# A change to a kernel

A Trainium2 kernel in raw Bass. Each change is traced through the code before it is run; then its result is given, and at the end why.

## The inputs

From the reference program:

~~~python
D_MODEL = 1024
BATCH = 1
SEQ = 256
DEPTH = 2
GRID_W = 64
CTX_LEN = 256
FNET_GROUPS = 4
FNET_GROUP_DIM = 128
FNET_WIDTH = FNET_GROUPS * FNET_GROUP_DIM
NA_HEADS = 8
NA_HEAD_DIM = 64
NA_WIDTH = NA_HEADS * NA_HEAD_DIM
NA_KH = 8
NA_KW = 16
NA_SCALE = NA_HEAD_DIM ** -0.5
MLA_HEADS = 8
MLA_Q_LORA = 256
MLA_KV_LORA = 128
MLA_NOPE_DIM = 64
MLA_ROPE_DIM = 32
MLA_V_DIM = 64
MLA_WIDTH = MLA_HEADS * MLA_V_DIM
MLA_SCALE = (MLA_NOPE_DIM + MLA_ROPE_DIM) ** -0.5
ATTN_BLOCK = 128
ROPE_BASE = 10000.0
N_BRANCH = 3
BRANCH_DIM = 512
FFN_HIDDEN = -(-8 * D_MODEL // (3 * 256)) * 256
NORM_EPS = 1e-5
DEEPNORM_ALPHA = (2 * DEPTH) ** 0.25
DEEPNORM_BETA = (8 * DEPTH) ** -0.25
IN_SIZES = (FNET_WIDTH, NA_WIDTH, NA_WIDTH, NA_WIDTH, MLA_Q_LORA, MLA_KV_LORA, MLA_ROPE_DIM, N_BRANCH * D_MODEL)
IN_DIM = int(sum(IN_SIZES))
IN_OFFSETS = [int(v) for v in np.cumsum(IN_SIZES)[:-1]]
N_MIXERS = 2
N_LAYERS_A = (DEPTH + N_MIXERS - 1) // N_MIXERS
LRU_WIDTH = D_MODEL
def setup_inputs(seed=0):
    out = dict(first_inputs(seed))
    for name, value in second_inputs(seed + 1).items():
        if name != "x":
            out[name + "_2"] = value
    return out
def setup_inputs(seed=0):
    import zlib
    import numpy as np
    out = dict(_drawn_inputs(seed))
    spreads = {}
    factors = {'c_ctx': 3.597,
     'b_mod': 3.173,
     'mla_q_norm_g': 8.0,
     'mla_kv_norm_g': 8.0,
     'w_qr': 4.685,
     'na_rpb': 8.0,
     'norm_mix_g_2': 3.459,
     'lru_b_y_2': 8.0,
     'lru_b_in_2': 6.433,
     'lru_conv_b_2': 5.9,
     'lru_b_a_2': 8.0,
     'lru_b_x_2': 8.0,
     'lru_b_out_2': 22.759,
     'norm_ffn_g_2': 3.703,
     'pool_scale_2': 4.201}
    for name, (base, spread) in spreads.items():
        noise = np.random.default_rng([zlib.crc32(name.encode()), seed]).standard_normal(out[name].shape)
        drawn = base * np.exp(spread * noise) if base else spread * noise
        out[name] = jnp.asarray(drawn.astype(out[name].dtype))
    for name, factor in factors.items():
        out[name] = (out[name] * factor).astype(out[name].dtype)
    return out
~~~

## The kernel

This version passes the check below. Parts that the changes do not touch are left out, as marked.

~~~python
from contextlib import ExitStack
import numpy as np
import concourse.bass as bass
from concourse import mybir
F32 = mybir.dt.float32
F32R = mybir.dt.float32r
ALU = mybir.AluOpType
ACT = mybir.ActivationFunctionType
AX = mybir.AxisListType
P = 128
D = 1024
KT = D // P
SEQ = 256
CTX = 256
TOK = SEQ + CTX
# ... lines 16 to 26 left out
C_ID, C_COS, C_SIN, C_WIN, C_ROT, C_SEL = 0, 128, 384, 640, 704, 736
C_KEEP = 768
# ... lines 29 to 44 left out
def constants():
# ... lines 46 to 50 left out
    for half in range(2):
# ... lines 52 to 61 left out
    t[:, C_SEL:C_SEL + 32] = np.tile(np.eye(32), (4, 1))
# ... lines 63 to 69 left out
    for half in range(2):
        rows = slice(half * P, half * P + P)
        at = C_DFT + 256 + half * SEQ
# ... lines 73 to 77 left out
        for half in range(2):
# ... lines 79 to 87 left out
class Counts:
    def __init__(self, eng, sems, own, dry=False):
        self.eng, self.sems, self.names, self.dry = eng, sems, own, dry
        self.start = {n: 0 for n in sems}
        self.count = {n: 0 for n in own}
        self.turn, self.stride = None, {}
        self.bank = {}
    def s(self, name):
        return self.start[name]
    def value(self, name, value):
        if self.turn is not None and self.stride.get(name):
            assert value > 0, (name, value)
            return self.turn * self.stride[name] + value
        assert value > 0 or self.dry, (name, value)
        return value
    def at(self, name, further=0):
        return self.value(name, self.start[name] + further)
    def own(self, name):
        return self.value(name, self.count[name])
    def up(self, name, by=1):
        assert name in self.names, name
        self.count[name] += by
        return self.sems[name]
OWN = {
    "sp": ["pair0_loaded", "pair1_loaded", "tokens_loaded", "vectors_loaded", "chunk0_loaded", "chunk1_loaded",
           "chunk2_loaded", "chunk3_loaded", "side_loaded", "out_done"],
    "act": ["weight_high", "act_read", "act_done", "x_normed", "modulated", "root_done",
# ... lines 115 to 121 stand in the diff
           "values_done", "features_done", "tokens_done", "squares_summed", "qkv_done", "rotary_done", "x_turned",
           "vectors_turned"],
    "pool": ["pool_done", "gated_done", "square_added"],
}
def build(nc, A, out, const):
    stack = ExitStack()
    offset = [16512]
    def sb(name, shape, dt=F32, at=None):
        size = 4
        for s in shape[1:]:
            size *= s
        if at is None:
            at = offset[0]
            offset[0] += (size + 31) // 32 * 32
        assert at + size <= 229344, (name, at + size)
        return nc.alloc_sbuf_tensor_at(name, list(shape), dt, offset=at)
    X = sb("X", [P, KT, TOK])
# ... lines 139 to 141 left out
    AL = sb("AL", [P, KT, TOK], F32R)
    SH = sb("SH", [P, 4, KT, P], F32R)
    SL = sb("SL", [P, 4, KT, P], F32R)
    RAW = [sb(f"RAW{p}", [P, KT, 2 * P]) for p in range(2)]
    SIDE = sb("SIDE", [P, KT, 512])
    YH_AT = offset[0]
    YH = sb("YH", [P, 4, TOK], F32R)
    YL = sb("YL", [P, 4, TOK], F32R)
    MACC = sb("MACC", [P, KT, TOK])
    VEC = sb("VEC", [P, 4, P])
    MODT = sb("MODT", [P, 4, 48, 3])
    CC = sb("CC", [P, KT, 32])
    CON = sb("CON", [P, C_KEEP])
    ONES = sb("ONES", [P, P])
# ... lines 156 to 161 stand in the diff
    FT = reg("FT", 0, [P, 4, TOK])
    U = reg("U", 2048, [P, 2, 4, 256])
    DFT = reg("DFT", 4096, [P, 1280])
    NQ = reg("NQ", 0, [P, 4, TOK])
    NK = reg("NK", 2048, [P, 4, TOK])
    NV = reg("NV", 4096, [P, 4, 512])
    BIAS = reg("BIAS", 6144, [P, HEADS, 6, GRID_W])
    RPB = reg("RPB", 10240, [P, HEADS, RPB_RUN])
    Q96 = reg("Q96", 0, [P, HEADS, TOK])
    K96 = reg("K96", 4096, [P, HEADS, TOK])
    MV = reg("MV", 8192, [P, 4, 512])
    SQ3 = reg("SQ3", 8192, [P, 3, TOK])
    RT = reg("RT", 9728, [P, 2, TOK])
    CQ = reg("CQ", 11264, [P, 2, TOK])
    CKV = reg("CKV", 12288, [P, TOK])
    KR = reg("KR", 12800, [P, TOK])
    ROPET = reg("ROPET", 10240, [P, 2, 256])
    PR = reg("PR", 10240, [P, 2, TOK])
    PTS = [reg("PTS", 11264, [P, 2, 4, 256]),
           SIDE[:, 0:4, :].rearrange("p a b -> p (a b)").rearrange("p (i j q) -> p i j q", i=2, j=4)]
    GATE = reg("GATE", 11264, [P, 4, TOK])
# ... lines 183 to 188 left out
    SQR = reg("SQR", 11264, [P, 2, TOK])
    MU = reg("MU", 11776, [P, TOK])
    RSTD = reg("RSTD", 12288, [P, TOK])
    VAR = reg("VAR", 12800, [P, TOK])
    NT = reg("NT", 0, [P, 2, TOK])
    A32 = reg("A32", 1024, [P, 2, TOK])
    XIN = nc.alloc_sbuf_tensor_at("XIN", [P, 4, D], F32, offset=16512 + 16384 * 5 + 16384 * 3)
    EARLY1, EARLY2, EARLY3 = (sb(f"EARLY{j + 1}", [P, KT, 512], at=at)
                              for j, at in enumerate((AH_AT, AL_AT, YH_AT)))
    VROWS = reg("VROWS", 8192, [P, 4, P])
# ... lines 199 to 204 left out
    MIX, BT = (MACC[:, 4 * j:4 * j + 4, :].rearrange("p g (t n) -> p g t n", t=2) for j in range(2))
# ... lines 206 to 208 left out
    PS = [stack.enter_context(nc.psum_tensor(f"ps{b}", [P, 512], F32)) for b in range(8)]
    sem = {n: stack.enter_context(nc.semaphore(n)) for names in OWN.values() for n in names}
    Y8H, Y8L = (y[:, :, :].rearrange("p a b -> p (a b)").rearrange("p (k n) -> p k n", k=KT) for y in (YH, YL))
    IDENT = CON[:, C_ID:C_ID + P]
# ... lines 213 to 217 left out
    place, tile_, row_ = {}, 0, 0
# ... lines 219 to 221 left out
        place[name] = (tile_, row_)
# ... lines 223 to 226 left out
    def mod(mat, chunk, v, k=None):
# ... lines 228 to 231 left out
    bmod = [("b_mod", 0), ("b_mod", 48), ("b_mod_2", 0), ("b_mod_2", 48)]
    def rows(w):
        return w.rearrange("(k p) n -> p k n", p=P)
    def gather_flipped(e):
        blocks = MODROW[:, :].rearrange("p (q a r) -> p q a r", q=4, a=4)
        for a in range(4):
            ins = e.matmul(PS[5][32 * a:32 * a + 32, 0:12], CON[:, C_SEL:C_SEL + 32], blocks[:, :, a, 0:3],
                           start=True, stop=True)
        return ins
    class Side:
        def __init__(self, mat, chunk, per_turn=0):
            self.mat, self.chunk, self.per_turn = mat, chunk, per_turn
        def at(self, K):
            return self.chunk if not self.per_turn or K.turn is None else K.turn * self.per_turn + self.chunk
# ... lines 246 to 251 stand in the diff
                e.wait_ge(sem["values_done"], K.at("values_done"))
            src = rows(wmod[self.mat])
# ... lines 254 to 259 stand in the diff
                e.wait_ge(sem["side_added"], K.at("side_added", j))
            for b in (4, 5):
                reader, count = K.bank[b]
                e.wait_ge(sem[reader], K.value(reader, count))
            for k in range(KT):
                g = k % 4
                ins = e.matmul(PS[4][32 * g:32 * g + 32, :], CC[:, k, :], SIDE[:, k, :], start=k < 4, stop=k >= 4)
            ins.then_inc(K.up("side_rows"), 1)
        def flip(self, e, K, j):
            e.wait_ge(sem["side_rows"], K.at("side_rows", j + 1))
            e.transpose(MODROW[:, :], PS[4][:, :]).then_inc(K.up("side_flipped"), 1)
        def pe_turn(self, e, K, j):
            e.wait_ge(sem["side_flipped"], K.at("side_flipped", j + 1))
            gather_flipped(e).then_inc(K.up("side_turned"), 1)
            for b in (4, 5):
                K.bank[b] = ("side_added", K.s("side_added") + j + 1)
        def dve(self, e, K, j):
            e.wait_ge(sem["side_turned"], K.at("side_turned", j + 1))
            c = self.at(K)
            name, first = bmod[self.mat]
            t, r = place[name]
            dyn = K.turn is not None and self.per_turn
            dst = MODT[:, self.mat, bass.ds(4 * c, 4), :] if dyn else MODT[:, self.mat, 4 * c:4 * c + 4, :]
            bias = VEC[:, t, bass.ds(4 * c + (r + first), 4)] if dyn else VEC[:, t, r + first + 4 * c:r + first + 4 * c + 4]
# ... lines 284 to 289 stand in the diff
        func = ACT.Copy
        offs = (0, P, 0, P)
        read = "aaaa"
        rhs = (AH, AL)
        tokens = (0, TOK)
        nxt = None
        loaded = False
        ready = None
        hold = False
        def __init__(self, w=None, cols=None, tokens=None, offs=None, rhs=None, rhs_count=KT, side=None, ready=None,
                     dst=None, func=None, scale=1.0, layer=0, col=0, h0=0, krow=0, kt=None, per_turn=0, tile0=0, b=0,
                     half=0, u=0, first=True, stats=None, mean=True, folded=False, prep=None,
                     by_k=False, late=0):
            self.w, self.cols, self.rhs_count, self.side, self.dst, self.scale = w, cols, rhs_count, side, dst, scale
            self.layer, self.col, self.h0, self.krow, self.per_turn, self.tile0 = layer, col, h0, krow, per_turn, tile0
# ... lines 305 to 321 left out
        def load(self, e, K):
            for p in range(2):
                if K.s("products"):
                    e.wait_ge(sem["weight_low"], K.at("weight_low", 2 * p - 6))
# ... lines 326 to 331 left out
        def split_dve(self, e, K, m):
# ... lines 333 to 335 left out
            e.tensor_tensor(SL[:, m, 0:kt, :], RAW[p][:, 0:kt, o:o + P], SH[:, m, 0:kt, :].bitcast(F32),
                            ALU.subtract).then_inc(K.up("weight_low"), 1)
        def order(self):
            first = 4 if self.by_k else 2 if self.late else 0
# ... lines 340 to 346 left out
        def pe(self, e, K):
# ... lines 348 to 350 left out
            for m, k in self.order():
# ... lines 352 to 356 left out
                if k == 0:
                    e.wait_ge(sem["weight_low"], K.at("weight_low", m - 3))
                    reader, count = K.bank[self.bank0 + m]
                    e.wait_ge(sem[reader], K.value(reader, count))
# ... lines 361 to 367 left out
                ins = e.matmul(ps, SL[:, m, k, :], xh, start=False, stop=k == self.kt - 1)
                if k == self.kt - 1:
                    ins.then_inc(K.up("products"), 1)
# ... lines 371 to 392 left out
        def dve(self, e, K):
            for m in range(4):
                if self.side and m == 0 and (self.by_k or self.hold):
                    self.side.flip(e, K, 0)
                if self.side and m == 3 and not (self.by_k or self.hold):
                    self.side.flip(e, K, 0)
                e.wait_ge(sem["products"], K.at("products", m + 1))
                self.read_dve(e, K, m)
                if m == 3 and self.side:
# ... lines 402 to 407 stand in the diff
            pass
        def read_dve(self, e, K, m):
            pass
    class First:
        def __init__(self, unit):
            self.unit = unit
            unit.loaded = True
        def sp(self, e, K):
            self.unit.load(e, K)
        def pe(self, e, K):
            pass
# ... lines 419 to 422 left out
        def dve(self, e, K):
            for m in range(4):
                self.unit.split_dve(e, K, m)
# ... lines 426 to 431 left out
    class Copied(Columns):
        read = "aaaa"
        def read_act(self, e, K, m):
            c0, c1 = self.wide(m)
            e.activation(self.dst(m), PS[m][:, 0:c1 - c0], self.func, scale=self.scale).then_inc(K.up("act_read"), 1)
# ... lines 437 to 444 left out
    class GeluLru(Gelu):
# ... lines 446 to 449 left out
        def act(self, e, K):
# ... lines 451 to 454 left out
            for k in range(KT):
                e.wait_ge(sem["one_minus_a2"], K.at("one_minus_a2", 4 * (k // 4) + 4))
# ... lines 457 to 464 left out
        def scan(self, e, K, half):
# ... lines 466 to 468 left out
            e.tensor_tensor(GI[:, t, :], GI[:, t, :], LT[:, t, :], ALU.mult).then_inc(K.up("dve_done"), 1)
            e.wait_ge(sem["dve_done"], K.own("dve_done"))
            for k in range(4 * half, 4 * half + 4):
                e.tensor_tensor_scan(XC[:, k, :], LA[:, k, :], GI[:, k, :], 0.0, ALU.mult, ALU.add) \
                    .then_inc(K.up("scanned"), 1)
        def dve(self, e, K):
            for half in range(2):
                t = slice(4 * half, 4 * half + 4)
                e.wait_ge(sem["decay_done"], K.at("decay_done", 4 * half + 4))
                e.tensor_tensor(XR[:, t, 0:SEQ], LA[:, t, :], LA[:, t, :], ALU.mult).then_inc(K.up("dve_done"), 1)
                e.wait_ge(sem["dve_done"], K.own("dve_done"))
                e.scalar_tensor_tensor(out=LT[:, t, :], in0=XR[:, t, 0:SEQ], scalar=1.0, in1=LT[:, t, :], op0=ALU.add,
                                       op1=ALU.mult).then_inc(K.up("one_minus_a2", 4), 4)
            for m in (0, 1):
                self.nxt.split_dve(e, K, m)
            self.scan(e, K, 0)
            for m in (2, 3):
                self.nxt.split_dve(e, K, m)
            self.scan(e, K, 1)
    class Values(Columns):
        read = "aaaa"
        hold = True
        def pe(self, e, K):
            for m in range(4):
                e.wait_ge(sem["weight_low"], K.at("weight_low", m - 3))
            for t in range(4):
                if t == 2 and self.side:
                    self.side.pe_rows(e, K, 0)
                reader, count = K.bank[t]
                e.wait_ge(sem[reader], K.value(reader, count))
                for k in range(KT):
# ... lines 500 to 502 left out
                    ins = e.matmul(PS[t][:, :], xl, SH[:, :, k, :], start=False, stop=k == KT - 1)
                ins.then_inc(K.up("products"), 1)
# ... lines 505 to 515 left out
    class Branch(Columns):
# ... lines 517 to 519 left out
        def read_dve(self, e, K, m):
# ... lines 521 to 524 left out
            if self.b == 0:
                e.tensor_tensor(acc, ps, gate, ALU.mult).then_inc(K.up("dve_read"), 1)
                return
            tmp = HT[:, m % 2, c0:c1]
            e.tensor_tensor(tmp, ps, gate, ALU.mult).then_inc(K.up("dve_read"), 1)
            e.wait_ge(sem["dve_read"], K.own("dve_read"))
            e.tensor_tensor(acc, acc, tmp, ALU.add).then_inc(K.up("dve_done"), 1)
            e.wait_ge(sem["dve_done"], K.own("dve_done"))
            if self.b == 2:
                e.tensor_copy(HH[:, i, c0:c1], acc).then_inc(K.up("dve_done"), 1)
                e.wait_ge(sem["dve_done"], K.own("dve_done"))
                e.tensor_tensor(HL[:, i, c0:c1], acc, HH[:, i, c0:c1].bitcast(F32), ALU.subtract) \
                    .then_inc(K.up("hidden_low"), 1)
    def stats_pool(e, K, first, tokens, mean):
        c0, c1 = tokens
        def total(t):
            e.wait_ge(sem["dve_read"], K.at("dve_read", t % 4 + 1))
# ... lines 542 to 545 left out
            e.tensor_tensor(S1[:, c0:c1], so_far, X[:, t, c0:c1], ALU.add).then_inc(K.up("pool_done"), 1)
        def add_square(t):
            e.wait_ge(sem["tile_squared"], K.at("tile_squared", t + 1 if first else t - 2))
            if t > 1:
                e.wait_ge(sem["square_added"], K.own("square_added"))
            e.tensor_tensor(S2[:, c0:c1], S2[:, c0:c1], SQR[:, t % 2, c0:c1], ALU.add).then_inc(K.up("square_added"), 1)
# ... lines 552 to 557 left out
    class Residual(Columns):
        read = "dddd"
        stats = True
        def read_dve(self, e, K, m):
# ... lines 562 to 565 left out
            for s, c in enumerate(range(c0, c1, SEQ)):
                ins = e.scalar_tensor_tensor(out=X[:, i, c:c + SEQ], in0=PS[m][:, c:c + SEQ], scalar=self.scale(s, i),
                                             in1=X[:, i, c:c + SEQ], op0=ALU.mult, op1=ALU.add)
                ins.then_inc(K.up("dve_read" if c + SEQ == c1 else "dve_done"), 1)
        def dve(self, e, K):
            if self.first and self.stats and K.turn is not None:
                e.wait_ge(sem["pool_done"], K.at("pool_done"))
                e.wait_ge(sem["tile_squared"], K.at("tile_squared"))
            if self.prep:
                self.prep(e, K)
            super().dve(e, K)
# ... lines 577 to 584 left out
            e.wait_ge(sem["dve_read"], K.at("dve_read", m))
# ... lines 586 to 601 left out
                e.wait_ge(sem["dve_read"], K.at("dve_read", m - 1))
# ... lines 603 to 610 left out
            e.tensor_tensor(HT[:, j, c0:c1], PS[m][:, 0:c1 - c0], SG[:, j, c0:c1], ALU.mult).then_inc(K.up("dve_read"), 1)
            e.wait_ge(sem["dve_read"], K.own("dve_read"))
            e.tensor_copy(HH[:, h, c0:c1], HT[:, j, c0:c1]).then_inc(K.up("dve_done"), 1)
            e.wait_ge(sem["dve_done"], K.own("dve_done"))
# ... lines 615 to 628 left out
            e.wait_ge(sem["dve_read"], K.own("dve_read"))
            e.tensor_copy(HH[:, h, 0:SEQ], ht).then_inc(K.up("dve_done"), 1)
            e.wait_ge(sem["dve_done"], K.own("dve_done"))
# ... lines 632 to 643 left out
    class Norm:
# ... lines 645 to 654 left out
        def pe(self, e, K):
# ... lines 656 to 659 left out
            if self.stats:
                c0, c1 = self.tokens
                reader, count = K.bank[6]
# ... lines 663 to 667 left out
        def pe_sums(self, e, K):
# ... lines 669 to 673 left out
                e.wait_ge(sem["dve_done"], K.at("dve_done"))
            for b in (6, 7):
                reader, count = K.bank[b]
# ... lines 677 to 680 left out
            ins = e.matmul(PS[7][:, 0:n], ONES[:, :], S2[:, c0:c1], start=True, stop=whole)
            if self.paired:
# ... lines 683 to 685 left out
                ins = e.matmul(PS[7][:, 0:n], ONES[:, :], SQR[:, 1, n:2 * n], start=False, stop=True)
# ... lines 687 to 703 left out
                e.tensor_scalar(MU[:, c0:c1], PS[6][:, 0:n], 1.0 / D, None, ALU.mult).then_inc(K.up("dve_done"), 1)
                e.wait_ge(sem["dve_done"], K.own("dve_done"))
                e.tensor_tensor(var, MU[:, c0:c1], MU[:, c0:c1], ALU.mult).then_inc(K.up("dve_done"), 1)
                e.wait_ge(sem["dve_done"], K.own("dve_done"))
                e.scalar_tensor_tensor(out=var, in0=PS[7][:, 0:n], scalar=1.0 / D, in1=var, op0=ALU.mult,
                                       op1=ALU.subtract).then_inc(K.up("dve_done"), 1)
                e.wait_ge(sem["dve_done"], K.own("dve_done"))
# ... lines 711 to 720 left out
        def dve(self, e, K):
            c0, c1 = self.tokens
            if self.prep:
                self.prep(e, K)
            if not self.split:
                self.dve_spread(e, K)
            e.wait_ge(sem["dve_done"], K.own("dve_done"))
            def centre(k):
                t = NT[:, k % 2, c0:c1]
                if k >= 2:
                    r = "x_normed" if self.write_x or self.to != "a" else "modulated"
                    e.wait_ge(sem[r], K.at(r, k - 1))
                if self.mean:
                    if k >= 2 or self.split:
                        e.tensor_tensor(t, X[:, k, c0:c1], MU[:, c0:c1], ALU.subtract).then_inc(K.up("dve_done"), 1)
                        e.wait_ge(sem["dve_done"], K.own("dve_done"))
                    e.tensor_tensor(t, t, RSTD[:, c0:c1], ALU.mult).then_inc(K.up("centred"), 1)
                else:
                    e.tensor_tensor(t, X[:, k, c0:c1], RSTD[:, c0:c1], ALU.mult).then_inc(K.up("centred"), 1)
            centre(0)
            for k in range(KT):
                if k + 1 < KT:
                    centre(k + 1)
                if self.to == "a":
                    e.wait_ge(sem["modulated"], K.at("modulated", k + 1))
                    a = A32[:, k % 2, c0:c1]
                    e.tensor_copy(AH[:, k, c0:c1], a).then_inc(K.up("dve_done"), 1)
                    e.wait_ge(sem["dve_done"], K.own("dve_done"))
                    e.tensor_tensor(AL[:, k, c0:c1], a, AH[:, k, c0:c1].bitcast(F32), ALU.subtract) \
                        .then_inc(K.up("input_low"), 1)
# ... lines 751 to 753 left out
                e.wait_ge(sem["dve_read"], K.at("dve_read"))
# ... lines 755 to 763 left out
                e.wait_ge(sem["centred"], K.at("centred", k + 1))
# ... lines 765 to 775 left out
                        e.wait_ge(sem["input_low"], K.at("input_low", k - 1))
# ... lines 777 to 800 left out
        def dve(self, e, K):
            self.norm.dve_spread(e, K)
# ... lines 803 to 808 left out
            e.wait_ge(sem["input_low"], K.at("input_low"))
# ... lines 810 to 817 left out
            e.wait_ge(sem["dve_read"], K.at("dve_read"))
# ... lines 819 to 893 left out
        def dve(self, e, K):
            for s in range(self.streams):
                for gp in range(2):
                    e.wait_ge(sem["branch_high"], K.at("branch_high", 2 * s + gp + 1))
                    y = slice(2 * gp, 2 * gp + 2), slice(s * SEQ, (s + 1) * SEQ)
                    e.tensor_tensor(YL[:, y[0], y[1]], PS[4 + gp][:, :].rearrange("p (g n) -> p g n", g=2),
                                    YH[:, y[0], y[1]].bitcast(F32), ALU.subtract).then_inc(K.up("branch_low"), 1)
# ... lines 901 to 904 left out
        def dve(self, e, K):
            e.wait_ge(sem["rpb_loaded"], K.at("rpb_loaded"))
            e.wait_ge(sem["act_read"], K.at("act_read"))
            for h in range(HEADS):
                base = RPB[:, h, 0:RPB_RUN]
                skew = bass.AP(base.tensor, base.offset + RPB_RUN - 1, [list(base.ap[0]), [-31, 6], [-1, GRID_W]])
                win = CON[:, C_WIN:C_WIN + GRID_W].unsqueeze(1).to_broadcast([P, 6, GRID_W])
                e.tensor_tensor(BIAS[:, h, :, :], skew, win, ALU.min).then_inc(K.up("bias_done"), 1)
    class Attention:
        SCORES = (6, 7, 2, 3)
        TURNED = (5, 1)
# ... lines 916 to 1036 left out
                    e.wait_ge(sem["dve_done"], K.own("dve_done"))
# ... lines 1038 to 1043 left out
                e.wait_ge(sem["dve_done"], K.own("dve_done"))
# ... lines 1045 to 1143 left out
            e.tensor_tensor(SM_ROPE[64:96, 0, :], PS[6][64:96, 0:SEQ], SIN, ALU.mult).then_inc(K.up("dve_done"), 1)
            e.wait_ge(sem["dve_done"], K.own("dve_done"))
            e.tensor_tensor(KR[64:96, 0:SEQ], KR[64:96, 0:SEQ], COS, ALU.mult).then_inc(K.up("dve_done"), 1)
            e.wait_ge(sem["dve_done"], K.own("dve_done"))
# ... lines 1148 to 1151 left out
            e.wait_ge(sem["dve_done"], K.own("dve_done"))
# ... lines 1153 to 1158 left out
            e.wait_ge(sem["dve_done"], K.own("dve_done"))
# ... lines 1160 to 1168 left out
                e.tensor_tensor(t, rotated, sin, ALU.mult).then_inc(K.up("dve_done"), 1)
                e.tensor_tensor(q, q, cos, ALU.mult).then_inc(K.up("dve_done"), 1)
                e.wait_ge(sem["dve_done"], K.own("dve_done"))
# ... lines 1172 to 1192 left out
            e.wait_ge(sem["dve_done"], K.at("dve_done", 1))
# ... lines 1194 to 1196 left out
            e.wait_ge(sem["dve_done"], K.at("dve_done", 1))
            self.vectors(e, K, VECTORS[:13], "constants_loaded")
            for k in range(KT):
                e.wait_ge(sem["dve_read"], K.at("dve_read", k + 1))
                if k >= 2:
                    e.wait_ge(sem["dve_done"], K.at("dve_done", 4 + 2 * k - 3))
# ... lines 1203 to 1206 left out
        def dve(self, e, K):
            e.memset(VROWS[:, :, :], 0.0).then_inc(K.up("dve_done"), 1)
            e.memset(ONES[:, :], 1.0).then_inc(K.up("dve_done"), 1)
            e.memset(SM[:, :], 0.0).then_inc(K.up("dve_done"), 1)
            e.memset(CC[:, :, :], 0.0).then_inc(K.up("dve_done"), 1)
            def add(k):
                if k:
                    e.wait_ge(sem["dve_done"], K.own("dve_done"))
                e.wait_ge(sem["dve_read"], K.at("dve_read", k + 1))
                if k:
                    e.tensor_tensor(S1[:, :], S1[:, :], X[:, k, :], ALU.add).then_inc(K.up("dve_done"), 1)
                else:
                    e.tensor_copy(S1[:, :], X[:, k, :]).then_inc(K.up("dve_done"), 1)
                e.wait_ge(sem["act_done"], K.at("act_done", k + 1))
                square = NT[:, k % 2, :]
                if k:
                    e.tensor_tensor(S2[:, :], S2[:, :], square, ALU.add).then_inc(K.up("dve_done"), 1)
                else:
                    e.tensor_copy(S2[:, :], square).then_inc(K.up("dve_done"), 1)
            for k in range(KT + 1):
                if k < KT:
                    e.wait_ge(sem["x_turned"], K.at("x_turned", k + 1))
                    e.tensor_copy(X[:, k, :], PS[k % 4][:, :]).then_inc(K.up("dve_read"), 1)
                if k:
                    add(k - 1)
            e.wait_ge(sem["vectors_turned"], K.at("vectors_turned", 1))
            e.tensor_copy(VEC[:, :, :], PS[6][:, :].rearrange("p (t r) -> p t r", t=4)).then_inc(K.up("copied_out"), 1)
# ... lines 1234 to 1238 left out
                    e.wait_ge(sem["dve_read"], K.at("dve_read", k - 3))
# ... lines 1240 to 1252 left out
    class EarlySides:
# ... lines 1254 to 1260 left out
        def dve(self, e, K):
            e.wait_ge(sem["copied_out"], K.own("copied_out"))
            name, first = bmod[0]
            t, r = place[name]
            for j in range(4):
                e.wait_ge(sem["side_rows"], K.at("side_rows", j + 1))
                e.transpose(MODROW[:, :], PS[4 + 2 * (j % 2)][:, :]).then_inc(K.up("side_flipped"), 1)
                e.wait_ge(sem["side_turned"], K.at("side_turned", j + 1))
                bias = VEC[:, t, r + first + 4 * j:r + first + 4 * j + 4].unsqueeze(2).to_broadcast([P, 4, 3])
                e.tensor_tensor(MODT[:, 0, 4 * j:4 * j + 4, :], PS[5][:, 0:12].rearrange("p (q v) -> p q v", v=3), bias,
                                ALU.add).then_inc(K.up("side_added"), 1)
        def pe(self, e, K):
# ... lines 1273 to 1276 left out
            def rows_of(j):
                e.wait_ge(sem[f"chunk{j}_loaded"], 16)
                if j >= 2:
                    e.wait_ge(sem["side_flipped"], K.at("side_flipped", j - 1))
                for k in range(KT):
                    g = k % 4
                    ins = e.matmul(PS[4 + 2 * (j % 2)][32 * g:32 * g + 32, :], CC[:, k, :], self.places[j][:, k, :],
# ... lines 1284 to 1289 left out
                e.wait_ge(sem["side_flipped"], K.at("side_flipped", j + 1))
# ... lines 1291 to 1311 left out
        def dve(self, e, K):
            e.wait_ge(sem["products"], K.at("products", -self.products))
            for j, k in enumerate(self.tiles):
                e.wait_ge(sem["gated_done"], K.at("gated_done", j + 1))
                e.tensor_copy(Y8H[:, k, :], XC[:, k, :]).then_inc(K.up("dve_done"), 1)
                e.wait_ge(sem["dve_done"], K.own("dve_done"))
                e.tensor_tensor(Y8L[:, k, :], XC[:, k, :], Y8H[:, k, :].bitcast(F32), ALU.subtract) \
                    .then_inc(K.up("hidden_low"), 1)
# ... lines 1320 to 1332 left out
        def dve(self, e, K):
            if self.tile0 == 0:
                e.memset(XR[:, :, 0:3], 0.0).then_inc(K.up("dve_done"), 1)
            super().dve(e, K)
# ... lines 1337 to 1356 left out
    class Gates(Columns):
# ... lines 1358 to 1360 left out
        def pe(self, e, K):
            for p in range(2):
                for i in range(KT):
# ... lines 1364 to 1366 left out
                    if p == 0:
                        reader, count = K.bank[i]
# ... lines 1369 to 1371 left out
                    for k in range(2):
# ... lines 1373 to 1378 left out
                        ins = e.matmul(PS[i][:, 0:SEQ], sl, Y8H[:, j, :], start=False, stop=k == 1)
# ... lines 1380 to 1382 left out
        def act(self, e, K):
            for p in range(2):
                for i in range(KT):
                    e.wait_ge(sem["products"], K.at("products", KT * p + i + 1))
                    e.activation((GI if p else LA)[:, i, :], PS[i][:, 0:SEQ], ACT.Sigmoid,
                                 bias=vec("lru_b_x_2" if p else "lru_b_a_2", i)).then_inc(K.up("act_read"), 1)
# ... lines 1389 to 1397 left out
        def dve(self, e, K):
            for m in range(4):
                self.nxt.split_dve(e, K, m)
    class PoolMix(Residual):
# ... lines 1402 to 1405 left out
        def pe(self, e, K):
            for b in (4, 5, 6, 7):
                reader, count = K.bank[b]
                e.wait_ge(sem[reader], K.value(reader, count))
            e.wait_ge(sem["constants_loaded"], K.at("constants_loaded"))
            def features(g):
                p = g // 2
                e.wait_ge(sem["weight_low"], K.at("weight_low", 2 * p - 2))
                e.wait_ge(sem["input_low"], K.at("input_low", 2 * g + 2 - KT))
                for t in range(2):
                    ps = PS[4 + g][:, 256 * t:256 * t + 256]
                    for k in range(2):
# ... lines 1418 to 1421 left out
                        ins = e.matmul(ps, xh, wl, start=False, stop=k == 1)
                ins.then_inc(K.up("features_done"), 1)
            def tokens(g):
                reader, count = K.bank[g]
                e.wait_ge(sem[reader], K.value(reader, count))
                e.wait_ge(sem["features_copied"], K.at("features_copied", g + 1))
                for j in range(2):
                    ps = PS[g][:, 256 * j:256 * j + 256]
                    e.matmul(ps, BT[:, g, 0, j * P:(j + 1) * P], MIX[:, g, 0, :], start=True, stop=False)
                    ins = e.matmul(ps[:, P:SEQ], BT[:, g, 1, j * P:(j + 1) * P], MIX[:, g, 1, P:SEQ], start=False,
                                   stop=True)
                ins.then_inc(K.up("products"), 1)
# ... lines 1434 to 1447 left out
        def read_dve(self, e, K, m):
            for j in range(2):
                i = 2 * m + j
                e.scalar_tensor_tensor(out=X[:, i, 0:SEQ], in0=PS[m][:, 256 * j:256 * j + 256], scalar=self.scale(0, i),
                                       in1=X[:, i, 0:SEQ], op0=ALU.mult, op1=ALU.add) \
                    .then_inc(K.up("dve_read" if j else "dve_done"), 1)
        def read_act(self, e, K, m):
            to = S2[:, :] if m == 0 else SQR[:, m % 2, :]
            e.wait_ge(sem["dve_read"], K.at("dve_read", m + 1))
# ... lines 1457 to 1462 left out
        def pool(self, e, K):
            for m in range(1, 3):
# ... lines 1465 to 1467 left out
                e.tensor_tensor(S2[:, :], S2[:, :], SQR[:, m % 2, :], ALU.add).then_inc(K.up("square_added"), 1)
    class Finish:
        def pool(self, e, K):
            pass
        def pe(self, e, K):
            for b in range(4):
                reader, count = K.bank[b]
                e.wait_ge(sem[reader], K.value(reader, count))
            e.wait_ge(sem["x_normed"], K.at("x_normed"))
            for t in range(2):
                for half in range(2):
                    for j in range(4):
                        ins = e.transpose(PS[2 * t + half][:, j * P:(j + 1) * P],
                                          OUTT[:, 4 * half + j, t * P:(t + 1) * P], IDENT)
                    ins.then_inc(K.up("x_turned"), 1)
        def dve(self, e, K):
            for n in range(0, 4, 2):
                e.wait_ge(sem["x_turned"], K.at("x_turned", n + 1))
                e.tensor_copy(OUTS[:, n // 2, 0:512], PS[n][:, :]).then_inc(K.up("copied_out"), 1)
# ... lines 1487 to 1497 left out
    class LruConst:
# ... lines 1499 to 1501 left out
        def dve(self, e, K):
            lam = vec("lru_lambda_2", 0, 8)
            w, z, y, q, m = (DER[:, j, :] for j in (8, 9, 10, 11, 5))
            def st(ins):
                ins.then_inc(K.up("dve_done"), 1)
                e.wait_ge(sem["dve_done"], K.own("dve_done"))
            st(e.tensor_scalar(w, lam, -1.0, None, ALU.mult))
            e.tensor_tensor(w, w, lam, ALU.max).then_inc(K.up("lambda_done"), 1)
            e.wait_ge(sem["silu_done"], K.at("silu_done", 1))
            st(e.tensor_scalar(z, w, 2.0, None, ALU.add))
            st(e.reciprocal(z, z))
            st(e.tensor_tensor(z, z, w, ALU.mult))
            st(e.tensor_tensor(y, z, z, ALU.mult))
            st(e.memset(q, 1.0 / 17))
            for n in (15, 13, 11, 9, 7, 5, 3, 1):
                st(e.tensor_tensor(q, q, y, ALU.mult))
                st(e.tensor_scalar(q, q, 1.0 / n, None, ALU.add))
            st(e.tensor_tensor(z, z, q, ALU.mult))
            st(e.tensor_scalar(m, lam, 0.0, None, ALU.min))
            st(e.scalar_tensor_tensor(out=z, in0=z, scalar=-2.0, in1=m, op0=ALU.mult, op1=ALU.add))
            st(e.tensor_scalar(DER[:, 6, :], z, 8.0, None, ALU.mult))
            e.tensor_scalar(DER[:, 7, :], z, -8.0, None, ALU.mult).then_inc(K.up("lambda_done"), 1)
            e.wait_ge(sem["lambda_done"], K.own("lambda_done"))
# ... lines 1525 to 1527 left out
    def prep_ln(gname, bname, row, alpha, mat, chunk_sc, streams):
        def f(e, K):
            e.tensor_scalar(DER[:, 0, :], vec(gname, row, 8), alpha, None, ALU.mult).then_inc(K.up("dve_done"), 1)
            e.tensor_scalar(DER[:, 1, :], vec(bname, row, 8), alpha, None, ALU.mult).then_inc(K.up("dve_done"), 1)
            if mat is not None:
                e.wait_ge(sem["side_added"], K.own("side_added"))
# ... lines 1534 to 1537 left out
    def prep_gain(mat, chunk, streams):
        def f(e, K):
            e.wait_ge(sem["side_added"], K.own("side_added"))
            for s in range(streams):
                e.tensor_scalar(DER[:, 4 + s, :], mod(mat, chunk, s), 1.0, None, ALU.add).then_inc(K.up("dve_done"), 1)
                e.wait_ge(sem["dve_done"], K.own("dve_done"))
        return f
    def prep_rms(gname, row, mat, chunk_sc):
        def f(e, K):
            e.wait_ge(sem["side_added"], K.own("side_added"))
            e.scalar_tensor_tensor(out=DER[:, 2, :], in0=mod(mat, chunk_sc, 2), scalar=1.0,
                                   in1=vec(gname, row, 8), op0=ALU.add, op1=ALU.mult).then_inc(K.up("dve_done"), 1)
            e.wait_ge(sem["dve_done"], K.own("dve_done"))
        return f
    def prep_pool(e, K):
        e.wait_ge(sem["side_added"], K.own("side_added"))
        e.tensor_tensor(DER[:, 3, :], mod(3, 2, 2), vec("pool_scale_2", 0, 8), ALU.mult).then_inc(K.up("dve_done"), 1)
        e.wait_ge(sem["dve_done"], K.own("dve_done"))
    seq = []
    wi = [A["w_in"][l] for l in range(2)]
# ... lines 1558 to 1565 stand in the diff
    def next_side(it):
        s = next(it, None)
        return Side(*s) if s else None
    seq.append(Start())
    for l in range(2):
        N = TOK if l == 0 else SEQ
        streams = N // SEQ
        tok = (0, N)
        it = sides(l)
        if l == 0:
            norm = Norm(tokens=tok, g=lambda k: DER[:, 0, k:k + 1], b=lambda k: DER[:, 1, k:k + 1], split=True,
# ... lines 1577 to 1580 left out
        seq.append(Copied(w=wi[l], cols=(0, 256), tokens=tok, side=next_side(it), ready=("input_low", True), by_k=True,
                          dst=lambda m, N=N: FT[:, m, 0:N]))
        if l == 0:
            first_unit = seq[-1]
        def merge(b, between=()):
            for half in range(2):
                g0 = 2464 + b * D + half * 512
                seq.append(Copied(w=wi[l], cols=(g0, g0 + 256), tokens=tok, side=next_side(it), func=ACT.Sigmoid,
                                  dst=lambda m, N=N: GATE[:, m, 0:N]))
# ... lines 1590 to 1594 left out
        seq.append(Copied(w=wi[l], cols=(512, 768), tokens=tok, side=next_side(it), scale=NA_SCALE,
                          dst=lambda m, N=N: NQ[:, m, 0:N]))
# ... lines 1597 to 1602 left out
        small = Compressed(w=wi[l], cols=(2048, 2304), offs=(0, P, 0, 64), tokens=tok,
                       dst=lambda m, N=N: (CQ[:, 0, 0:N], CQ[:, 1, 0:N], CKV[:, :], KR[:, :])[m])
# ... lines 1605 to 1611 left out
        for half in range(2):
            seq.append(Residual(w=A["w_out"][l], cols=(half * 512, half * 512 + 256), tokens=tok, rhs=(HH, HL),
                                ready=("hidden_low", True), late=4 if half == 0 else 0, side=next_side(it), tile0=4 * half, first=half == 0,
                                scale=lambda s, i: DER[:, 4 + s, i:i + 1], prep=prep_gain(l, 2, streams) if half == 0 else None))
        seq.append(Norm(tokens=tok, g=lambda k: DER[:, 0, k:k + 1], b=lambda k: DER[:, 1, k:k + 1],
                        sc=lambda s, k: DER[:, 2 + s, k:k + 1], sh=lambda s, k, l=l: mod(l, 3, s, k),
                        prep=prep_ln("ln1_g", "ln1_b", 8 * l, ALPHA, l, 4, streams)))
        assert next(it, None) is None, "a modulation chunk has no place"
        def down(krow, kt, half, per, side, last):
            return Down(w=A["w_ffn_down"][l], cols=(half * 512, half * 512 + 256), tokens=tok, krow=krow, kt=kt,
# ... lines 1622 to 1633 stand in the diff
                        sc=lambda s, k: DER[:, 2 + s, k:k + 1], sh=lambda s, k: mod(1, 0, s, k),
                        to=None if final else "a", stats=final,
                        prep=prep_ln("ln2_g", "ln2_b", 8 * l, 1.0 if final else ALPHA, None if final else 1, 1, 2)))
    lat = (0, SEQ)
    def rms(gname, row, mat, chunk, **kw):
        return Norm(tokens=lat, mean=False, write_x=False, eps=RMS_EPS, sc=lambda s, k: DER[:, 2, k:k + 1],
                    sh=lambda s, k: mod(mat, chunk, 2, k), prep=prep_rms(gname, row, mat, chunk + 1), **kw)
    def mlp(layer):
        w1, w2 = A["ffn_w1_2"][layer], A["ffn_w2_2"][layer]
        def part(base, per, first, last=False):
            units = [UpSquared(by_k=first and u == 0, w=w1, cols=(base * P + 512 * u, base * P + 512 * u + 256), per_turn=per * P, h0=4 * u,
                               ready=("input_low", True)) for u in range(2)]
            units += [Down(w=w2, cols=(half * 512, half * 512 + 256), tokens=lat, krow=base, kt=8, per_turn=per,
                           tile0=4 * half, first=half == 0, stats=last, mean=False, rhs_count=8,
# ... lines 1648 to 1661 left out
    seq += [Residual(w=A["lru_w_out_2"][0], cols=(half * 512, half * 512 + 256), tokens=lat, tile0=4 * half,
                     first=half == 0, mean=False, folded=half == 0, rhs=(Y8H, Y8L), ready=("hidden_low", True),
# ... lines 1664 to 1709 left out
def write_programs(groups, sems, nc, stack):
    starts, strides, banks = count_signals(groups, sems)
    def program(engine, eng):
        K = Counts(eng, sems, OWN[engine])
        for gi, (turns, sections) in enumerate(groups):
# ... lines 1715 to 1719 left out
            elif any(stride[n] for n in K.names):
                if engine == "pe":
                    for b, (reader, v) in sorted(banks[gi].items()):
                        if v > begin[reader]:
                            before, count = K.bank[b]
                            if before != reader or v - stride[reader] < count:
                                eng.wait_ge(sems[before], count)
# ... lines 1727 to 1770 left out
~~~

## The check

Each version is built for the chip and then run in the instruction-level simulator with its race detector on. The run must end, and the outputs must be finite and agree with the reference within bounds. A version can fail by a data race, a semaphore race, a deadlock, NaN or inf, wrong values, a read of memory that it has not written, or a refusal by the build. The simulator fills memory that was never written with NaN and refuses most reads of bytes that still belong to an earlier tile.

## Change 1, to the kernel above

~~~diff
--- before.py
+++ after.py
@@ -115,7 +115,7 @@
             "exp_done", "turned_copied", "branch_high", "features_copied", "queries_copied", "constants_loaded",
             "rpb_loaded", "latent_w_loaded", "silu_done", "last_squared", "normed_squared", "decay_done",
             "tap_done", "tile_squared"],
-    "dve": ["weight_low", "dve_read", "side_flipped", "side_added", "dve_done", "centred", "input_low", "one_minus_a2", "scanned",
+    "dve": ["weight_low", "dve_read", "side_summed", "side_flipped", "side_added", "dve_done", "centred", "input_low", "one_minus_a2", "scanned",
             "max_done", "probs_ready", "branch_low", "keys_copied", "hidden_low", "var_done",
             "rotary_copied", "rotated_done", "lambda_done", "bias_done", "latent_normed", "copied_out"],
     "pe": ["products", "squares_added", "side_rows", "side_turned", "sums_done", "scores_done", "probs_turned",
@@ -156,6 +156,7 @@
     MODROW = sb("MODROW", [P, 512])
     DER = sb("DER", [P, 12, KT])
     SM = sb("SM", [P, 16])
+    SIDESUM = sb("SIDESUM", [P, 16])
     REG = offset[0]
     def reg(name, at, shape, dt=F32):
         return sb(name, shape, dt, at=REG + 4 * at)
@@ -246,6 +247,8 @@
         def sp(self, e, K, j):
             if K.s("side_rows") + j:
                 e.wait_ge(sem["side_rows"], K.at("side_rows", j))
+            if K.s("side_summed"):
+                e.wait_ge(sem["side_summed"], K.at("side_summed"))
             if K.s("qkv_done"):
                 e.wait_ge(sem["qkv_done"], K.at("qkv_done"))
             if K.s("values_done"):
@@ -254,6 +257,8 @@
             c = self.at(K)
             s = src[:, :, c * 512:(c + 1) * 512] if K.turn is None or not self.per_turn else src[:, :, bass.ds(c * 512, 512)]
             e.dma_start(SIDE[:, :, :], s).then_inc(K.up("side_loaded", 16), 16)
+        def sums(self, e, K, m):
+            pass
         def pe_rows(self, e, K, j):
             e.wait_ge(sem["side_loaded"], K.at("side_loaded", 16 * (j + 1)))
             if K.s("side_added") + j:
@@ -284,6 +289,47 @@
             ps = PS[5][:, 0:12].rearrange("p (q v) -> p q v", v=3)
             e.tensor_tensor(dst, ps, bias.unsqueeze(2).to_broadcast([P, 4, 3]), ALU.add) \
                 .then_inc(K.up("side_added"), 1)
+    class SideOnDve(Side):
+        V = 2
+        PARTS = {1: range(0, 5), 2: range(5, KT)}
+        def pe_rows(self, e, K, j):
+            pass
+        def sums(self, e, K, m):
+            for k in self.PARTS.get(m, ()):
+                v = CC[:, k, self.V:self.V + 1]
+                if k == 0:
+                    e.wait_ge(sem["side_loaded"], K.at("side_loaded", 16))
+                    e.tensor_scalar(MODROW[:, :], SIDE[:, k, :], v, None, ALU.mult).then_inc(K.up("dve_done"), 1)
+                    continue
+                e.wait_ge(sem["dve_done"], K.own("dve_done"))
+                last = k == KT - 1
+                e.scalar_tensor_tensor(out=MODROW[:, :], in0=SIDE[:, k, :], scalar=v, in1=MODROW[:, :], op0=ALU.mult,
+                                       op1=ALU.add).then_inc(K.up("side_summed" if last else "dve_done"), 1)
+        def flip(self, e, K, j):
+            e.wait_ge(sem["side_summed"], K.own("side_summed"))
+            e.transpose(VAR[:, :], MODROW[:, :]).then_inc(K.up("dve_done"), 1)
+            e.wait_ge(sem["dve_done"], K.own("dve_done"))
+            e.tensor_reduce(SIDESUM[:, :], VAR[:, :].rearrange("p (b i) -> p b i", i=32), AX.X, ALU.add) \
+                .then_inc(K.up("side_flipped"), 1)
+        def pe_turn(self, e, K, j):
+            reader, count = K.bank[5]
+            e.wait_ge(sem[reader], K.value(reader, count))
+            e.wait_ge(sem["side_flipped"], K.at("side_flipped", j + 1))
+            blocks = SIDESUM[:, :].rearrange("p (q a) -> p q a", a=4)
+            for a in range(4):
+                ins = e.matmul(PS[5][32 * a:32 * a + 32, 0:4], CON[:, C_SEL:C_SEL + 32], blocks[:, :, a],
+                               start=True, stop=True)
+            ins.then_inc(K.up("side_turned"), 1)
+            K.bank[5] = ("side_added", K.s("side_added") + j + 1)
+        def dve(self, e, K, j):
+            e.wait_ge(sem["side_turned"], K.at("side_turned", j + 1))
+            c = self.at(K)
+            name, first = bmod[self.mat]
+            t, r = place[name]
+            dyn = K.turn is not None and self.per_turn
+            dst = MODT[:, self.mat, bass.ds(4 * c, 4), self.V] if dyn else MODT[:, self.mat, 4 * c:4 * c + 4, self.V]
+            bias = VEC[:, t, bass.ds(4 * c + (r + first), 4)] if dyn else VEC[:, t, r + first + 4 * c:r + first + 4 * c + 4]
+            e.tensor_tensor(dst, PS[5][:, 0:4], bias, ALU.add).then_inc(K.up("side_added"), 1)
     class Unit:
         kt = KT
         bank0 = 0
@@ -402,6 +448,8 @@
                     self.side.dve(e, K, 0)
                 if self.nxt:
                     self.nxt.split_dve(e, K, m)
+                if self.side:
+                    self.side.sums(e, K, m)
         def pool(self, e, K):
             pass
         def read_act(self, e, K, m):
@@ -1558,8 +1606,8 @@
     def sides(layer):
         return iter(SIDES[layer])
     SIDES = {
-        0: [(0, c) for c in range(4, 12)] + [(2, c) for c in range(4)],
-        1: [(2, c) for c in range(9, 12)] + [(3, c) for c in range(9)],
+        0: [(0, c) for c in range(4, 12)] + [(1, c) for c in range(4)],
+        1: [(1, c) for c in range(9, 12)] + [(2, c) for c in range(9)],
     }
     def up_gated(l, tokens, col, h0, per, side, by_k=False):
         return UpGated(by_k=by_k, layer=l, tokens=tokens, col=col, h0=h0, per_turn=per, side=side, ready=("input_low", True))
@@ -1622,12 +1670,12 @@
                         rhs_count=kt, per_turn=per, side=side, tile0=4 * half, first=half == 0, stats=last, late=0 if half else 2,
                         scale=lambda s, i: DER[:, 4 + s, i:i + 1],
                         prep=prep_gain(l, 5, streams) if half == 0 else None)
-        hosted = [(2, c) for c in range(4, 9)] if l == 0 else [(3, 9), (3, 10), (3, 11)]
+        hosted = [(1, c) for c in range(4, 9)] if l == 0 else [(2, 9), (2, 10), (2, 11)]
         hosted = [Side(*c) for c in hosted] + [None] * (5 - len(hosted))
         seq += [up_gated(l, tok, 2048 + 256 * u, 2 * u, 0, hosted[u], by_k=u == 0) for u in range(3)]
         seq += [down(16, 6, half, 0, hosted[3 + half], False) for half in range(2)]
-        body = [up_gated(l, tok, 256 * u, 2 * u, 1024, Side(1, u, 6) if l == 0 else None) for u in range(4)]
-        body += [down(0, 8, half, 8, Side(1, 4 + half, 6) if l == 0 else None, True) for half in range(2)]
+        body = [up_gated(l, tok, 256 * u, 2 * u, 1024, SideOnDve(3, u, 6) if l == 0 else None) for u in range(4)]
+        body += [down(0, 8, half, 8, SideOnDve(3, 4 + half, 6) if l == 0 else None, True) for half in range(2)]
         seq.append(("loop", 2, body))
         final = l == 1
         seq.append(Norm(tokens=tok, g=lambda k: DER[:, 0, k:k + 1], b=lambda k: DER[:, 1, k:k + 1],
~~~

### Trace

1. The hunks, in order.
   - `OWN["dve"]` gains the semaphore `side_summed`.
   - `SIDESUM` [P,16] fp32 is added in SBUF, before `REG`.
   - `Side.sp` gains a guarded wait on `side_summed`, and `Side` gains an empty `sums`.
   - New class `SideOnDve` touches `SIDE`, `CC`, `MODROW`, `VAR`, `SIDESUM`, PSUM bank 5, `MODT[..., 2]`, `dve_done`, `side_summed`, `side_flipped`, `side_turned` and `side_added`.
   - The column `dve` calls `side.sums(e, K, m)` after each split.
   - `SIDES` and `hosted` are renumbered from matrices 2 and 3 to 1 and 2.
   - The loop body of layer 0 hosts `SideOnDve(3, u, 6)` for u = 0..5.

2. Space. X, AH, AL, SH and SL take 5×16384. RAW, SIDE and YH+YL take 3×16384, and MACC 16384. This agrees with the XIN offset, and MACC ends at 163968. VEC 2048, MODT 2304, CC 1024, CON 3072, ONES 512, MODROW 2048, DER 384 and SM 64 make 11456, so the old `REG` is 175424 and the new one 175488. The highest printed region, VAR or KR, ends at 13312 words: 175488 + 53248 = 228736, below 229344. The printed regions fit. The omitted `reg` lines could only matter above 13464 words.

3. Are matrix 1's chunks ready when used? The norm after layer 0 reads `mod(1, 0, ...)` and prepares chunk 1, which are side chunks 0..3, now in `SIDES[0]`. Layer 1's gate 2 uses side chunks 4 and 5, hosted as 4..8 in layer 0. Shift 3 and scale 4 use 6..9, and gate 5 uses 10 and 11; 9..11 come first in `SIDES[1]`. Matrix 2 gets 0..8 in layer 1 and then 9, 10, 11. Matrix 3 gets 6·turn + u over two turns, which is 0..11. `SIDES` lengths stay 12 and 12. Coverage closes.

4. Is the sum correct? `MODROW[p,n]` becomes the sum over k of `CC[p,k,2]*SIDE[p,k,n]`. The 32×32 block transpose puts `MODROW[32g+r, 32b+i]` at `VAR[32g+i, 32b+r]`. The reduction over the inner 32 gives `SIDESUM[32g+i, b]`, with b = 4q + a. The matmul with the tiled identity `C_SEL` sums over g and writes `PS[5][32a+i, q]`, which is element 128q+32a+i, the old layout. The printed users of matrix 3 read stream 2 (`mod(3, 2, 2)`). Values close for the printed users.

5. Operands. The transpose is SBUF to SBUF in 32×32 blocks, which the Trainium skill's VectorE page gives as the engine's form. The scalar is a [P,1] fp32 operand. The final add has one PSUM input, [P,4] against [P,4]. Each matmul output starts at partition 32a. These are legal.

6. Same-engine hazards. Each accumulating step for k = 1..7 first does `e.wait_ge(sem["dve_done"], K.own("dve_done"))`, so the previous `MODROW` write has completed. k = 7 raises `side_summed`, and `flip` waits on it. The reduction follows a wait on the transpose. The next section's k = 0 write of `MODROW` comes after the old transpose, whose completion `flip` awaited. Before the loop, the last reader of `MODROW` is the PE gather, covered by the wait on `side_turned` in `dve`. `SIDESUM` is covered by `side_turned` as well. These close. Whether `VAR` shares bytes with HT, SG or the hidden buffers depends on omitted lines; it is left open.

7. Bank 5: `pe_turn` waits for the recorded reader and then records `side_added`. Bank 4 keeps its old reader and is not written by the new side. The carried-bank waits at the loop are partly printed. No fault appears there.

8. Now the reuse of the single `SIDE` buffer. The old ordering was `e.wait_ge(sem["side_rows"], K.at("side_rows", j))`. `SideOnDve.pe_rows` is `pass`, so `side_rows` does not advance inside the loop. That wait is then met by rows from before the loop and protects no loop read. The whole protection is:
   `if K.s("side_summed"): e.wait_ge(sem["side_summed"], K.at("side_summed"))`.
   `K.s` returns `self.start[name]`, the plain start without the turn. `value` adds `turn * stride` separately.

9. Loop by hand. Each section raises `side_summed` once, so the stride is 6. Nothing before the loop raises it.
   - Turn 0, u=0: start 0, guard false. No prior DVE sum exists and the PE's last read is covered by `side_rows`. Sound.
   - Turn 0, u=1: start 1, wait for 1. Sound.
   - Turn 0, u=5: start 5, wait for 5. Sound.
   - Turn 1, u=0: the start is still 0, so the Python guard emits no wait. The value needed is 6.
   - Turn 1, u=1: wait for 6+1 = 7. Sound by itself.
   The loop code is emitted once with a runtime turn, as `bass.ds(c * 512, 512)` and `K.turn` show, so the skipped wait is absent in both turns.

10. Does something else hold SP back at turn 1, u=0? `qkv_done` and `values_done` were met before the loop. The weight load waits for `weight_low` at 2p−6, so p = 1 asks for start − 4. `pe` needs `m - 3`, so the section start already counts its own four splits; start − 4 is therefore the splits of the preceding section's weights, here those of u=5. DVE makes those splits as `self.nxt.split_dve` during u=4, before the sums of u=5 at m = 1 and 2. So this wait does not order the new load behind those sums. The unit's own `sp` is omitted, but the weight wait shown cannot supply the missing order.

11. Could the loop edge itself synchronise engines? Its lines are partly omitted. The printed design argues otherwise: waits carry `turn * stride`, and `Residual.dve` adds explicit cross-turn waits on `pool_done` and `tile_squared`. The PE bank waits at the loop are explicit too. On the printed lines nothing orders SP's next turn after DVE's sums.

12. Consequence. The DMA of chunk 6 into all of `SIDE` can be issued while the DMA of chunk 5 is still landing, or while DVE reads `SIDE[:, k, :]` for k = 0..7 of u=5. The Trainium skill's DMA page says two DMAs on one queue are not ordered, and only a waited completion semaphore orders them. Both also raise `side_loaded`, so DVE's wait for chunk 5 could be met by increments from both DMAs. This second symptom has the same cause.

13. After the loop, layer 1's first `Side.sp` has a non-zero start, 12, and waits for all sums. That edge is sound.

14. Ranking. The missing cross-turn wait leaves an unordered overwrite of `SIDE`, a write against both an earlier write and DVE reads. The mixed increments on `side_loaded` are the second form of the same fault, and wrong matrix 3 values would follow. With the race detector on, the forecast is a data race on `SIDE` at the start of the second turn. The doubt rests on the omitted loop edge.

Verdict before the run: it fails with a data race (chance of passing: 12 in 100).

### Result

The version failed with a data race.

~~~text
RaceCondition: Single-core race (core 0)
WRITE(SIDE_56) without proper synchronization with prior op WRITE(SIDE_56) that updates side_loaded to 368, but this WRITE only waited on side_loaded >= 352. Both are SDMA packets (numbered per (queue, engine) ring, over the whole run, in the order their producers registered them): prior is packets on HWDGE queue of SP (qSPDynamicHW) engines 0,1,2,3,4,5,6,7,8,9,10,11,12,13,14,15 (#100 on engine 0); current is packets on HWDGE queue of SP (qSPDynamicHW) engines 0,1,2,3,4,5,6,7,8,9,10,11,12,13,14,15 (#103 on engine 0): same ring (engine 0), but no packet from #100 up to (not including) #103 carr [cut]
Prior Instruction I-450 :  SP DMACopy out=[dt.float32@SIDE_56_set:[[4096, 128], [512, 8], [1, 512]], R64[SP_bcreg0_lo:SP_bcreg0_hi]] in=[dt.float32@in_w_mod_2_set:R[SP_tmp_448][[6144, 128], [786432, 8], [1, 512]], R64[SP_bcreg0_lo:SP_bcreg0_hi]] queue=qSPDynamicHW mode=Copy oob_is_err=True cce_op=AluOpType.bypass single_packet=False ant_dge_precooked=True  update:S[side_loaded]+=16
Current Instruction I-315 :  SP DMACopy out=[dt.float32@SIDE_56_set:[[4096, 128], [512, 8], [1, 512]], R64[SP_bcreg0_lo:SP_bcreg0_hi]] in=[dt.float32@in_w_mod_2_set:R[SP_tmp_313][[6144, 128], [786432, 8], [1, 512]], R64[SP_bcreg0_lo:SP_bcreg0_hi]] queue=qSPDynamicHW mode=Copy oob_is_err=True cce_op=AluOpType.bypass single_packet=False ant_dge_precooked=True  update:S[side_loaded]+=16
~~~

## Trying a fix

Step 9 found it. The prior write, I-450, is chunk u=5, the 23rd load (23*16 = 368); the current, I-315, is the next turn's u=0, covered only to u=4 (352). The message's ring note is cut. `side_added` already stands at 21, so its wait needs no zero-start guard.

~~~diff
--- before.py
+++ after.py
@@ -293,4 +293,7 @@
         V = 2
         PARTS = {1: range(0, 5), 2: range(5, KT)}
+        def sp(self, e, K, j):
+            e.wait_ge(sem["side_added"], K.at("side_added", j))
+            super().sp(e, K, j)
         def pe_rows(self, e, K, j):
             pass
~~~

Each `side_added` follows, through `side_turned` and `side_flipped`, all eight reads of `SIDE` and the wait for its load. With 21 before the loop and stride 6, the second turn's u=0 waits for 27. The later wait could deadlock if the side load preceded the weight load, but the existing `side_summed` waits passed in the same position. Left-out uses of `VAR` and the carried bank 5 remain the main doubt. Chance of passing: 80 in 100.

The patched version passed the check.

The run confirms that the wait for 27 orders the second turn's first load behind u=5's sums, and that the feared deadlock is absent; the patched version was not run on a chip. It cures the fault and keeps the change. It gives up the overlap of the load with the flip, gather and add. The count of 21 rests partly on left-out lines that place `EarlySides`. No other printed guard has this slip.

## Why change 1 failed

A wait guarded by a plain start count is dropped from the first section of a loop body emitted once if nothing raised its semaphore before the loop. `K.s` leaves out the turn. Before the change, `side_rows`, raised in `Side.pe_rows`, protected the reuse of `SIDE`; the empty method removed that.

A chip can be harmed (not run). The Trainium skill's DMA page says that the writes of two DMAs on one queue are not ordered without a completion wait, and that two in flight on one semaphore can satisfy a wait early.

The trace in hindsight. The forecast was right for the right cause. Steps 8 and 9 decided it. Recounted, the region end 228736, the stride 6 and the start 12 after the loop hold. Steps 10 and 11 rested on a left-out unit `sp` and left-out loop lines; the result bears out both, since neither ordered the new load. The overwrite of `SIDE` under DVE's reads, in step 12, is likely but is not the reported pair; the patched version's wait rules it out too. The use of `VAR`, left open in step 6, caused no failure in the patched version's run.

To carry over. When a wait in a loop body emitted once is guarded in Python by a plain start count, compute that guard for each section up to the first that raises the semaphore: if nothing raised it before the loop, the waits of those sections are missing in every turn. When a class empties a method that raised a semaphore, check which buffer reuse relied on it.
